# A change to a kernel

A Trainium2 kernel in raw Bass. Each change is traced through the code before it is run; then its result is given, and at the end why.

## The inputs

From the reference program:

~~~python
D_MODEL = 2048
BATCH = 1
SEQ = 512
DEPTH = 1
DEC_BATCH = 1
DEC_SEQ = 32
PAST_LEN = 512
CHUNK = 64
MIX_WIDTH = D_MODEL
A_DK = 64
A_DV = 2 * A_DK
A_HEADS = (MIX_WIDTH // 2) // A_DV
B_DH = 64
B_HEADS = (MIX_WIDTH // 2) // B_DH
B_KV_HEADS = B_HEADS // 4
B_GROUP = B_HEADS // B_KV_HEADS
WINDOW = 128
WINDOW_CHUNKS = WINDOW // CHUNK
D_FF = ((11 * D_MODEL // 4) + 127) // 128 * 128
CONV_W = 3
Q_BLOCK = 128
EPS = 1e-6
NEG = -1e30
A_QW = A_HEADS * 2 * A_DK
A_KW = A_HEADS * 2 * A_DK
A_VW = A_HEADS * A_DV
B_QW = B_HEADS * B_DH
B_KW = B_KV_HEADS * B_DH
B_VW = B_KV_HEADS * B_DH
IN_WIDTH = A_QW + A_KW + A_VW + B_QW + B_KW + B_VW
IN_SPLITS = [A_QW, A_QW + A_KW, A_QW + A_KW + A_VW, A_QW + A_KW + A_VW + B_QW,
             A_QW + A_KW + A_VW + B_QW + B_KW]
kernel_name = 'hybrid_diffattn_sinkswa_convffn_stream'
~~~

The reference program's inputs, by name, type and shape:

~~~text
x_prompt: float32 [1, 512, 2048]
x_sample: float32 [1, 32, 2048]
cache_a_k: float32 [1, 1, 512, 8, 128]
cache_a_v: float32 [1, 1, 512, 8, 128]
cache_b_k: float32 [1, 1, 128, 4, 64]
cache_b_v: float32 [1, 1, 128, 4, 64]
state_conv: float32 [1, 1, 2, 11264]
c_prompt: float32 [1, 2048]
c_sample: float32 [1, 2048]
w_mod: float32 [1, 2048, 12288]
b_mod: float32 [1, 12288]
g_attn: float32 [1, 2048]
w_in: float32 [1, 2048, 4608]
lambda_q1: float32 [1, 64]
lambda_k1: float32 [1, 64]
lambda_q2: float32 [1, 64]
lambda_k2: float32 [1, 64]
subln_g: float32 [1, 128]
sinks: float32 [1, 16]
w_out: float32 [1, 2048, 2048]
g_ffn: float32 [1, 2048]
w_up: float32 [1, 2048, 11264]
conv_w: float32 [1, 3, 11264]
conv_b: float32 [1, 11264]
w_down: float32 [1, 5632, 2048]
g_final: float32 [2048]
~~~

## The kernel

This version passes the check below. Parts that the changes do not touch are left out, as marked.

~~~python
from contextlib import ExitStack
import concourse.bass as bass
from concourse import mybir
F32 = mybir.dt.float32
F32R = mybir.dt.float32r
ALU = mybir.AluOpType
ACT = mybir.ActivationFunctionType
AX = mybir.AxisListType
P = 128
D = 2048
KT = D // P
TP, TS = 512, 32
T = TP + TS
QT = TP // P
# ... lines 15 to 17 left out
BLK = 8
CW = BLK * P
NR = 4
NW = 4
PAST = 512
CHUNK = 64
A_HEADS, A_DK, A_DV = 8, 64, 128
# ... lines 25 to 27 left out
DFF = 5632
FT = DFF // P
GRP = 4
NG = FT // GRP
EPS = 1e-6
LAMBDA_INIT = 0.2
NEG_LARGE = -2.0 ** 110
LOWEST = -3.0e38
ZSLABS = 36
ZH = 2 * ZSLABS
OH = 2 * KT
MOD_FIRST = 4
# ... lines 40 to 46 stand in the diff
def slope_b(h):
    return 2.0 ** (-8.0 * (h + 1) / B_HEADS)
SLABS = [(x, h) for h in range(A_HEADS) for x in "qkv"]
# ... lines 50 to 52 left out
SLAB_OF = {x: s for s, x in enumerate(SLABS)}
# ... lines 54 to 65 left out
    for u, first in ((0, 54), (1, 56), (2, 58), (4, 66), (5, 68), (6, 70)):
# ... lines 67 to 99 left out
def pv_blocks(t):
# ... lines 101 to 109 left out
    first = (P, 0, 0, [(129 * e, P, "new", 0, 64 * e, 64, 64 * e, P * e) for e in range(2)])
# ... lines 111 to 116 left out
for _k, (_hf, _p, _n, _t, _x) in enumerate(SLOTS):
    if _k and SLOTS[_k - 1][3] is not None and has_out(SLOTS[_k - 1][3]):
        BANK6.append(("p", SLOTS[_k - 1][3]))
    if _x:
        BANK6.append(("x",) + _x)
USE6 = {x: n + 1 for n, x in enumerate(BANK6)}
OUTS = [t for t in range(len(TURNS)) if has_out(t)]
OUT_COUNT = {t: n + 1 for n, t in enumerate(OUTS)}
OUT_A = {t: n + 1 for n, t in enumerate([t for t in OUTS if is_a(t)])}
OUT_B = {t: n + 1 for n, t in enumerate([t for t in OUTS if not is_a(t)])}
# ... lines 127 to 133 stand in the diff
    if _hf + 2 < ZH + OH:
        STREAM.append(("w", _hf + 2))
RAW_OF = {x: r for r, x in enumerate(STREAM)}
# ... lines 137 to 141 left out
LOADED = {}
_count = [0] * NR
for _r, _x in enumerate(STREAM):
    _count[_r % NR] += 16 * (chunk_dmas(_x[1]) if _x[0] == "w" else 1)
# ... lines 146 to 152 stand in the diff
F_BANKS = (0, 6, 4)
def build(nc, A, O):
    w_in, w_out, w_mod = A["w_in"][0], A["w_out"][0], A["w_mod"][0]
    w_up, w_down = A["w_up"][0], A["w_down"][0]
    scratch = nc.dram_tensor("x_transposed", (KT, P, T), F32, kind="Internal").ap()
    ctx = ExitStack()
    with ctx:
        def on(stack, name, shape, dt=F32):
            return stack.enter_context(nc.sbuf_tensor(name, shape, dt))
# ... lines 162 to 170 stand in the diff
        mod = on(ctx, "mod", [P, MOD_TILES, 2])
        cs = on(ctx, "cs", [P, KT, 2])
        ident = on(ctx, "ident", [P, P])
        ones = on(ctx, "ones", [P, P])
        tiny = on(ctx, "tiny", [P, 16])
        sinks = on(ctx, "sinks", [P, B_HEADS])
        stats = on(ctx, "stats", [P, 4, 20])
# ... lines 178 to 184 stand in the diff
        x_hi = on(ctx, "x_hi", [P, KT, T], F32R)
# ... lines 186 to 193 stand in the diff
        zq = [on(st1, f"zq{i}", [P, T]) for i in range(2)]
        zk = [on(st1, f"zk{i}", [P, T]) for i in range(2)]
        zv = on(st1, "zv", [P, T])
# ... lines 197 to 210 left out
        gsub = on(st1, "gsub", [P, P])
# ... lines 212 to 224 left out
        st3.close()
        ps = ctx.enter_context(nc.psum_tensor("ps", [P, 8, 512], F32))
        psw = ps[:, :, :].rearrange("p b n -> p (b n)")
        def bank(b, n=1):
            return psw[:, 512 * b:512 * (b + n)]
        G = [bank(0), bank(1)]
# ... lines 231 to 237 stand in the diff
        sq_ok, ss_ok, sd_ok, rs_ok = sem("sq_ok"), sem("ss_ok"), sem("sd_ok"), sem("rs_ok")
        m_used, m_late, mod_ok = sem("m_used"), sem("m_late"), sem("mod_ok")
        n_mul, n_aff, n_hi, x_ok = sem("n_mul"), sem("n_aff"), sem("n_hi"), sem("x_ok")
        act_own, dve_own, pool_own = sem("act_own"), sem("dve_own"), sem("pool_own")
        s_hi, s_lo = sem("s_hi"), sem("s_lo")
        g_done, g_free = sem("g_done"), sem("g_free")
        lam_dot, lam_exp, small_ok = sem("lam_dot"), sem("lam_exp"), sem("small_ok")
        tab_ok = sem("tab_ok")
        t_score, t_ttr, t_exp, t_comb = sem("t_score"), sem("t_ttr"), sem("t_exp"), sem("t_comb")
        b6_done, b6_free = sem("b6_done"), sem("b6_free")
        t_pv, t_o, t_rstd, t_on_a, t_on_b = sem("t_pv"), sem("t_o"), sem("t_rstd"), sem("t_on_a"), sem("t_on_b")
        t_ot, t_otev = sem("t_ot"), sem("t_otev")
        st_k, st_v, ld_pk, ld_pv = sem("st_k"), sem("st_v"), sem("ld_pk"), sem("ld_pv")
        xr = [sem(f"xr{i}") for i in range(4)]
        u_done, u_ev, c_gate, c_val, c_silu, y_mul, y_hi_ok, y_ok = (
            sem(x) for x in ("u_done", "u_ev", "c_gate", "c_val", "c_silu", "y_mul", "y_hi_ok", "y_ok"))
        d_done, d_ev = sem("d_done"), sem("d_ev")
        f_mul, f_t, f_eva, f_evd, store = sem("f_mul"), sem("f_t"), sem("f_eva"), sem("f_evd"), sem("store")
        uc_t, uc_ev = sem("uc_t"), sem("uc_ev")
        ld_sub, st_win, st_conv = sem("ld_sub"), sem("st_win"), sem("st_conv")
        ext_ok, cv_ok = sem("ext_ok"), sem("cv_ok")
        block = ctx.enter_context(nc.Block())
        def w_in_cols(s):
# ... lines 261 to 264 left out
            if x == "q":
                head = 2 * B_GROUP * m + (i - A_HEADS) % 4
                return [(base + B_DH * head, B_DH), (base + B_DH * (head + B_GROUP), B_DH)]
# ... lines 268 to 295 stand in the diff
                elif x[1] < ZH:
                    s, half = x[1] // 2, x[1] % 2
                    at = 0
                    for c0, n in w_in_cols(s):
                        src = w_in[1024 * half:1024 * half + 1024, c0:c0 + n]
                        sp.dma_start(dst[:, :, at:at + n], src.rearrange("(k p) n -> p k n", p=P)
                                     ).then_inc(ld_raw[slot], 16)
                        at += n
                else:
                    n, half = (x[1] - ZH) // 2, x[1] % 2
                    if half == 0:
                        sp.dma_start(dst, w_out[0:1024, P * n:P * n + P].rearrange("(k p) n -> p k n", p=P)
                                     ).then_inc(ld_raw[slot], 16)
                    else:
                        for u in range(2):
                            for m in range(2):
                                r0 = 1024 + 512 * m + 256 * u
                                src = w_out[r0:r0 + 256, P * n:P * n + P]
                                sp.dma_start(dst[64 * u:64 * u + 64, 4 * m:4 * m + 4, :],
                                             src.rearrange("(i p) n -> p i n", p=64)
                                             ).then_inc(ld_raw[slot], 16)
            def up(c, nth, j, k, base):
                slot = c % NR
                sp.wait_ge(s_lo, nth - NR + 1)
                sp.dma_start(w_raw[slot][:, :].rearrange("p (k n) -> p k n", n=P),
                             w_up[1024 * k:1024 * k + 1024, bass.ds(base + P * j, P)]
                             .rearrange("(k p) n -> p k n", p=P)).then_inc(ld_raw[slot], 16)
            def down(c, nth, g, n0_):
                slot = c % NR
                sp.wait_ge(s_lo, nth - NR + 1)
                sp.dma_start(w_raw[slot][:, :].rearrange("p (k n) -> p k n", n=256),
                             w_down[bass.ds(g * (GRP * P), GRP * P), P * n0_:P * n0_ + 256]
# ... lines 328 to 342 stand in the diff
                sp.dma_start(O["y_p"][0, :, 512 * q:512 * q + 512].rearrange("(t p) n -> p t n", p=P),
                             y_nat[:, 0:QT, 512 * q:512 * q + 512]).then_inc(store, 16)
                sp.dma_start(O["y_s"][0, :, 512 * q:512 * q + 512],
                             y_nat[0:TS, QT, 512 * q:512 * q + 512]).then_inc(store, 16)
            sp.wait_ge(store, 16 * 8)
        @block.gpsimd
        def _(pool):
            own = [0]
            def step(ins):
                own[0] += 1
                ins.then_inc(pool_own, 1)
                pool.wait_ge(pool_own, own[0])
            pool.memset(ones[:, :], 1.0).then_inc(consts, 1)
            step(pool.memset(ident[:, :], 0.0))
            pool.affine_select(out=ident[:, :], in_=ident[:, :], compare_op=ALU.not_equal, fill=1.0, base=0,
# ... lines 358 to 363 stand in the diff
                if item == "p":
                    return
                if item == "s":
                    lo = 0 if ki < A_HEADS else P - TS
                    for x, b, sm in (("v", v_nat[ki % 2], st_v), ("k", k_nat, st_k)):
                        if ki < A_HEADS:
                            dst = O[f"a{x}_s"][0, 0, :, ki, :]
                        else:
                            m = ki - A_HEADS
                            dst = O[f"b{x}_s"][0, 0, lo:, 2 * m:2 * m + 2, :].rearrange("t h d -> t (h d)")
                        pool.dma_start(dst, b[0:TS, 4 * P:5 * P]).then_inc(sm, 16)
                elif ki < A_HEADS:
                    dst = O[f"a{item}_p"][0, 0, :, ki, :].rearrange("(t p) d -> p t d", p=P)
                    pool.dma_start(dst, buf[:, 0:512].rearrange("p (t d) -> p t d", d=P)).then_inc(sem_, 16)
                else:
                    m = ki - A_HEADS
                    dst = O[f"b{item}_p"][0, 0, :, 2 * m:2 * m + 2, :].rearrange("t h d -> t (h d)")
# ... lines 381 to 452 left out
            for r in range(4):
                dst = O["conv_p" if r < 2 else "conv_s"][0, 0, r % 2, :].rearrange("(j p) -> j p", p=P)
                pool.dma_start(dst, u_rows[0:2 * FT, r, :]).then_inc(st_conv, 16)
# ... lines 456 to 458 left out
        def _(act):
            own = [0]
            def step(ins):
                own[0] += 1
# ... lines 463 to 470 stand in the diff
            act.dma_start(rows[2 * KT:3 * KT, GT, :], tiled(A["g_final"])).then_inc(ld_rows, 16)
            for i in range(3):
                act.dma_start(rows[0:2 * FT, CONV_W + i, :], tiled(A["conv_w"][0, i])).then_inc(ld_rows, 16)
            act.dma_start(rows[0:2 * FT, CONV_B, :], tiled(A["conv_b"][0])).then_inc(ld_rows, 16)
            for i in range(2):
                act.dma_start(rows[0:2 * FT, STATE + i, :], tiled(A["state_conv"][0, 0, i])).then_inc(ld_rows, 16)
# ... lines 477 to 494 stand in the diff
                    act.wait_ge(x_ok, KT * 2 * n + kt - 1)
                for a, c, g in ((0, TP, 0), (TP, TS, 1)):
                    ins = act.activation(h[:, a:a + c], src[:, a:a + c], ACT.Identity,
                                         bias=mod[:, shift_row + kt, g:g + 1],
# ... lines 499 to 518 stand in the diff
                    act.wait_ge(b6_done, USE6[("p", pt)])
                    if pv_blocks(pt)[0][0] == P:
                        n = P * len(pv_blocks(pt)[0][3])
                        act.activation(probsT[:, 0:n], B6[:, 0:n], ACT.Copy).then_inc(b6_free, 1)
                    else:
                        act.activation(probsT[:, 0:P], B6[:, 0:P], ACT.Copy)
                        act.activation(probsT[0:TS, P:P + TS], B6[0:TS, P:P + TS], ACT.Copy).then_inc(b6_free, 1)
# ... lines 526 to 531 left out
                if t is not None:
                    act.wait_ge(t_ttr, t + 1)
                    st = stats[:, t % 4, :]
# ... lines 535 to 643 left out
            for kt in range(0, KT, 2):
                act.wait_ge(f_t, kt + 1)
                b = F_BANKS[kt % 3]
                act.activation(y_nat[:, 0:QT, P * kt:P * kt + P],
                               bank(b)[:, :].rearrange("p (t n) -> p t n", n=P), ACT.Copy)
                act.activation(y_nat[0:TS, QT, P * kt:P * kt + P], bank(b + 1)[0:TS, 0:P], ACT.Copy
                               ).then_inc(f_eva, 1)
        @block.vector
        def _(dve):
            own = [0]
            def step(ins):
# ... lines 655 to 668 stand in the diff
                    return
                step(dve.tensor_tensor(sq, x[:, kt, :], x[:, kt, :], ALU.mult))
                ins = dve.tensor_tensor(acc, acc, sq, ALU.add)
                if kt == KT - 1:
# ... lines 673 to 694 stand in the diff
            def normalise(n, x, t, h, rstd):
                def mul(kt):
                    dve.tensor_tensor(t[kt % 2], x[:, kt, :], rstd, ALU.mult).then_inc(n_mul, 1)
                mul(0)
                for kt in range(KT):
                    if kt + 1 < KT:
                        mul(kt + 1)
# ... lines 702 to 719 stand in the diff
                buf = zq[i % 2] if x == "q" else zk[i % 2] if x == "k" else zv
                a, n = HALF[hf % 2]
                ins = dve.tensor_scalar(buf[:, a:a + n], G[hf % 2][:, 0:n], SCALE if x == "q" else 1.0, None, ALU.mult)
                j = hf - MOD_FIRST
                if 0 <= j < MOD_TILES - MOD_EARLY:
                    tile = MOD_EARLY + j
                    ins = dve.tensor_scalar(mod[:, tile, :], G[hf % 2][:, H0:H0 + 2], cols[:, BT, tile:tile + 1], None,
                                            ALU.add)
                ins.then_inc(g_free, 1)
            def softmax_max(t):
# ... lines 730 to 732 left out
                st, sb, segs = stats[:, t % 4, :], scores[t % 2], segments(t)
# ... lines 734 to 737 left out
                for np_, pc, sc, n, tc, e, _q, _k, c in segs:
                    first = LOWEST if is_a(t) else sinks[0:np_, head(e):head(e) + 1]
# ... lines 740 to 772 left out
            for k, (hf, part, parts, t, item) in enumerate(SLOTS):
# ... lines 774 to 791 left out
                if hf is None:
                    for kt in TAIL_SPLITS[k - TAIL]:
                        dve.wait_ge(n_hi, KT + kt + 1)
                        dve.tensor_tensor(x_lo[:, kt, :], oT[:, kt, :], x_hi[:, kt, :].bitcast(F32), ALU.subtract
                                          ).then_inc(x_ok, 1)
                if t is not None and has_out(t):
                    combine(t)
                if pt is not None and is_a(pt):
                    dve.wait_ge(t_rstd, OUT_A[pt])
# ... lines 801 to 807 stand in the diff
                                                   scalar=mod[:, gate + n, g:g + 1], in1=x1[:, n, a:a + m],
                                                   op0=ALU.mult, op1=ALU.add)
                return ins
            for hf in range(ZH, ZH + OH):
                if hf + 2 < FC0:
# ... lines 813 to 817 left out
                gated(n, h, G[h], GT_A).then_inc(g_free, 1)
                if h:
                    dve.wait_ge(g_free, hf + 1)
# ... lines 821 to 831 stand in the diff
                ins = dve.memset(ext[x][:, 0:2], 0.0)
            ins.then_inc(d_ev, 4)
            def conv(x, J, done):
                tile = J + FT * x
                dve.tensor_copy(ext[x][:, TP + 2:TP + 4], cols[:, STATE:STATE + 2, bass.ds(tile, 1)]
# ... lines 837 to 841 left out
                dve.tensor_scalar(cv[x][:, :], ext[x][:, 2:T + 4], w(2), cols[:, CONV_B, bass.ds(tile, 1)],
                                  ALU.mult, ALU.add).then_inc(cv_ok, 1)
# ... lines 844 to 852 left out
            def hidden(J, par, jj, f, has_down, last):
# ... lines 854 to 873 left out
                for a, n, g in ((0, TP, 0), (TP, TS, 1)):
                    ins = dve.tensor_tensor(y_lo[par][:, jj, a:a + n], cv[1][:, a + 2 * g:a + 2 * g + n],
# ... lines 876 to 886 left out
            for n in range(8):
                if n >= 2:
                    lo_ffn((LAST_DOWN + n, None))
                for q in range(4 * (n % 2), 4 * (n % 2) + 4):
                    down_out(q, n // 2, GRP * (NG - 1) + n // 2)
                    if q % 2:
                        dve.wait_ge(d_ev, 4 + 8 * (GRP * (NG - 1) + n // 2) + q + 1)
                        add_square(4 * (n // 2) + q // 2, x1, cv[0][:, 0:T], cv[1][:, 0:T])
            inverse(2, ext[0][:, 0:T])
            for kt in range(KT):
                if kt >= 2:
                    dve.wait_ge(f_t, kt - 1)
                dve.scalar_tensor_tensor(out=cv[kt % 2][:, 0:T], in0=x1[:, kt, :], scalar=cols[:, GT, 2 * KT + kt:2 * KT + kt + 1],
                                         in1=ext[0][:, 0:T], op0=ALU.mult, op1=ALU.mult).then_inc(f_mul, 1)
                if kt >= 2 and kt % 2 == 0 or kt == KT - 1:
                    for o in ([kt - 1] if kt < KT - 1 else [kt]):
                        dve.wait_ge(f_t, o + 1)
                        b = F_BANKS[o % 3]
                        dve.tensor_copy(y_nat[:, 0:QT, P * o:P * o + P],
                                        bank(b)[:, :].rearrange("p (t n) -> p t n", n=P))
# ... lines 907 to 940 stand in the diff
                return pe.matmul(out[:, 0:n], lo_w, hi_x, start=False, stop=last)
            def late_mod(j, hf):
                for part in range(2):
                    x = ("mod", j, part)
                    raw = RAW_OF[x] % NR
                    pe.wait_ge(ld_raw[raw], LOADED[x])
                    for k in range(BLK):
                        mm = pe.matmul(G[hf % 2][:, H0:H0 + 2], w_raw[raw][:, P * k:P * k + P], cs[:, BLK * part + k, :],
                                       start=(part == 0 and k == 0), stop=(part == 1 and k == BLK - 1))
                mm.then_inc(m_late, 1)
            def tiles(hf, kts):
                s, h = hf // 2, hf % 2
                a, n = HALF[h]
                for kt in kts:
                    c = 2 * s + kt // BLK
                    if kt == 0:
                        if hf >= 2:
                            pe.wait_ge(g_free, hf - 1)
# ... lines 959 to 965 stand in the diff
                    mm = products(G[h], n, w_hi[c % NW][:, w], w_lo[c % NW][:, w], x_hi[:, kt, a:a + n],
                                  x_lo[:, kt, a:a + n], kt == 0, kt == KT - 1)
                    if kt == KT - 1:
                        mm.then_inc(g_done, 1)
            def z_ready(ki_or_qi, what):
                pe.wait_ge(g_free, 2 * SLAB_OF[(what, ki_or_qi)] + 2)
            def score(t):
# ... lines 973 to 978 left out
                for np_, pc, _sc, _n, _tc, e, q0, keys, _c in segments(t):
                    r = slice(64 * e, 64 * e + 64)
                    for src, k0, n in keys:
# ... lines 982 to 984 left out
                        mm = pe.matmul(S[t % 2][0:np_, pc:pc + n], zq[qi % 2][r, q0:q0 + np_], kk, start=True, stop=True)
# ... lines 986 to 1023 left out
            def kv_item(ki, x):
# ... lines 1025 to 1029 left out
                elif x == "s":
                    pe.transpose(B6[0:TS, 0:P], zv[:, TP:T], ident[:, :])
                    mm = pe.transpose(B6[0:TS, P:2 * P], zk[ki % 2][:, TP:T], ident[:, :])
                elif x == "p":
                    pe.wait_ge(ld_pk, 16 * (ki + 1))
                    for t in range(4 if ki < A_HEADS else 1):
                        mm = pe.transpose(B6[:, P * t:P * t + P], past_k[:, P * t:P * t + P], ident[:, :])
                else:
                    for t in range(0 if ki < A_HEADS else 3, QT):
                        mm = pe.transpose(B6[:, P * t:P * t + P], zk[ki % 2][:, P * t:P * t + P], ident[:, :])
                mm.then_inc(b6_done, 1)
            for k, (hf, part, parts, t, item) in enumerate(SLOTS):
# ... lines 1042 to 1055 left out
                if hf is not None:
                    tiles(hf, range(n * part + n // 2, n * part + n))
            for hf in range(ZH, ZH + OH):
                tiles(hf, range(KT))
            sum_squares(1, n2[1])
# ... lines 1061 to 1067 stand in the diff
                        pe.wait_ge(u_ev, J * 4 + (2 * x + h - 3))
                    for kt in range(KT):
                        c = f[0] + 2 * x + kt // BLK
                        if kt % BLK == 0 and h == 0:
                            lo_ready((c, f[1]))
                        if isinstance(J, int) and J == 0 and x == 0 and h == 0:
                            pe.wait_ge(x_ok, 2 * KT + kt + 1)
                        w = slice(P * (kt % BLK), P * (kt % BLK) + P)
                        mm = products(bank(2 * x + h), n, w_hi[c % NW][:, w], w_lo[c % NW][:, w], x_hi[:, kt, a:a + n],
                                      x_lo[:, kt, a:a + n], kt == 0, kt == KT - 1)
                    mm.then_inc(u_done, 1)
            def down(Jd, f, par):
                for q in range(8):
                    c, nn, h = f[0] + q // 4, q % 4 // 2, q % 2
                    if q % 4 == 0:
                        lo_ready((c, f[1]))
                    pe.wait_ge(d_ev, Jd * 8 + (q + 1))
                    a, n = HALF[h]
                    for kt in range(GRP):
                        w = slice(256 * kt + P * nn, 256 * kt + P * nn + P)
                        mm = products(bank(4 + q % 4), n, w_hi[c % NW][:, w], w_lo[c % NW][:, w], y_hi[par][:, kt, a:a + n],
                                      y_lo[par][:, kt, a:a + n], kt == 0, kt == GRP - 1)
                    mm.then_inc(d_done, 1)
# ... lines 1091 to 1131 left out
def kernel(**inputs):
# ... lines 1133 to 1136 left out
    arrays, A, O = {}, {}, {}
# ... lines 1138 to 1140 left out
        A[name] = nc.dram_tensor(f"in_{name}", a.shape, mybir.dt.from_np(a.dtype), kind="ExternalInput").ap()
    for name, shape in _OUTS:
        O[name] = nc.dram_tensor(f"out_{name}", shape, F32, kind="ExternalOutput").ap()
# ... lines 1144 to 1146 left out
~~~

## The check

Each version is built for the chip and then run in the instruction-level simulator with its race detector on. The run must end, and the outputs must be finite and agree with the reference within bounds. A version can fail by a data race, a semaphore race, a deadlock, NaN or inf, wrong values, a read of memory that it has not written, or a refusal by the build. The simulator fills memory that was never written with NaN and refuses most reads of bytes that still belong to an earlier tile.

## Change 1, to the kernel above

~~~diff
--- before.py
+++ after.py
@@ -40,7 +40,12 @@
 MOD_EARLY = 32
 MOD_TILES = 96
 SH_A, SC_A, GT_A, SH_F, SC_F, GT_F = range(0, MOD_TILES, KT)
-MR = 4
+EG = 512
+EGT = EG // P
+E_GROUPS = MOD_EARLY // EGT
+EK = CW // EG
+EPG = KT // EK
+EC = E_GROUPS * EPG
 TAB = 640
 def slope_a(h):
     return 2.0 ** (-8.0 * (h + 1) / A_HEADS)
@@ -127,7 +132,13 @@
 def prev_out(k, back):
     t = SLOTS[k - back][3] if k >= back else None
     return t if t is not None and has_out(t) else None
-STREAM = [("w", 0), ("w", 1)]
+X_AT = 8
+SUM_AT = X_AT + KT + 2
+LAG = NW
+NORM_AT = {32 + 2 * k if k < 4 else 40 + 2 * (k - 4) if k < 8 else 56 + 2 * (k - 8): k for k in range(12)}
+def early_tile(g):
+    return (SC_A if g % 2 else SH_A) + EGT * (g // 2)
+STREAM = [("e", _e) for _e in range(EC)] + [("w", 0), ("w", 1)]
 for _hf in range(ZH + OH):
     if MOD_FIRST <= _hf < MOD_FIRST + MOD_TILES - MOD_EARLY:
         STREAM += [("mod", _hf - MOD_FIRST, 0), ("mod", _hf - MOD_FIRST, 1)]
@@ -146,7 +157,8 @@
     LOADED[_x] = _count[_r % NR]
 FFN_RAW = list(_count)
 FC0 = ZH + OH
-assert len(STREAM) % NR == FC0 % NR == 0
+SC0 = EC + FC0
+assert len(STREAM) % NR == FC0 % NR == EC % NR == 0
 LOOP_CHUNKS = 2 * GRP * 6
 LAST_DOWN = 4 * GRP + LOOP_CHUNKS * (NG - 1) // 2
 ROW_COUNTS = [2 * KT, MOD_TILES, 3 * KT] + [2 * FT] * 6
@@ -162,9 +174,6 @@
         def sem(name):
             return ctx.enter_context(nc.semaphore(name))
         w_raw = [on(ctx, f"w_raw{i}", [P, CW]) for i in range(NR)]
-        early = ExitStack()
-        x_nat = [on(early, f"x_nat{i}", [P, D]) for i in range(QT)]
-        early.close()
         w_hi = [on(ctx, f"w_hi{i}", [P, CW], F32R) for i in range(NW)]
         w_lo = [on(ctx, f"w_lo{i}", [P, CW], F32R) for i in range(NW)]
         cols = on(ctx, "cols", [P, 9, P])
@@ -178,7 +187,7 @@
         eps, minus_half, neg_lam = tiny[:, 0:1], tiny[:, 1:2], tiny[:, 2:3]
         CT, BT, GT, CONV_W, CONV_B, STATE = 0, 1, 2, 3, 6, 7
         early = ExitStack()
-        wm = [on(early, f"wm{i}", [P, KT, 256]) for i in range(MR)]
+        x_nat = [on(early, f"x_nat{i}", [P, D]) for i in range(QT + 1)]
         early.close()
         y_nat = on(early, "y_nat", [P, QT + 1, D])
         early.close()
@@ -186,8 +195,12 @@
         x_lo = on(ctx, "x_lo", [P, KT, T], F32R)
         st0 = ExitStack()
         xT = on(st0, "xT", [P, KT, T])
-        x_nat.append(on(st0, "x_nat_sample", [P, D]))
-        n0 = [on(st0, f"n0_{x}", [P, T]) for x in ("sq", "acc", "rstd", "t0", "t1", "h0", "h1")]
+        n0_sq = [on(st0, f"n0_sq{i}", [P, T]) for i in range(2)]
+        n0_acc, n0_rstd = on(st0, "n0_acc", [P, T]), on(st0, "n0_rstd", [P, T])
+        lam = [on(st0, f"lambda{i}", [P, A_DK]) for i in range(4)]
+        c_parts = on(st0, "c_parts", [P, KT, 4], F32R)
+        mod_rows = [on(st0, f"mod_rows{i}", [P, EG]) for i in range(2)]
+        pair = on(st0, "pair", [P, 2])
         rows = on(st0, "rows", [P, 9, P])
         st0.close()
         st1 = ExitStack()
@@ -231,7 +244,9 @@
         S = [bank(2, 2), bank(4, 2)]
         B6, B7 = bank(6), bank(7)
         ld_x, ld_rows, ld_small, scratch_out = sem("ld_x"), sem("ld_rows"), sem("ld_small"), sem("scratch_out")
-        ld_m = [sem(f"ld_m{i}") for i in range(MR)]
+        ld_c, c_hi, c_lo = sem("ld_c"), sem("c_hi"), sem("c_lo")
+        e_ev, e_t, e_tev = sem("e_ev"), sem("e_t"), sem("e_tev")
+        sq_mul, sq_add = sem("sq_mul"), sem("sq_add")
         ld_raw = [sem(f"ld_raw{i}") for i in range(NR)]
         consts, rows_t, rows_ev, cs_ok = sem("consts"), sem("rows_t"), sem("rows_ev"), sem("cs_ok")
         xt_t, xt_ev = sem("xt_t"), sem("xt_ev")
@@ -268,28 +283,24 @@
             return [(base + B_HEADS * B_DH + (256 if x == "v" else 0) + P * m, P)]
         @block.sync
         def _(sp):
-            for t in range(QT):
-                sp.dma_start(x_nat[t][:, :], A["x_prompt"][0, P * t:P * t + P, :]).then_inc(ld_x, 16)
-            sp.dma_start(x_nat[QT][0:TS, :], A["x_sample"][0]).then_inc(ld_x, 16)
-            for c in range(MOD_EARLY // 2):
-                if c == 6:
+            for r, x in enumerate(STREAM):
+                slot = r % NR
+                if r == SUM_AT + 2:
                     sp.wait_ge(xt_ev, KT)
                     sp.dma_start(scratch.rearrange("k p t -> p k t"), xT[:, :, :]).then_inc(scratch_out, 16)
-                if c >= MR:
-                    sp.wait_ge(m_used, c - MR + 1)
-                sp.dma_start(wm[c % MR][:, :, :],
-                             w_mod[:, 256 * c:256 * c + 256].rearrange("(k p) n -> p k n", p=P)
-                             ).then_inc(ld_m[c % MR], 16)
-            for r, x in enumerate(STREAM):
-                slot = r % NR
                 if r >= NR:
                     old = STREAM[r - NR]
-                    if old[0] == "w":
-                        sp.wait_ge(s_lo, old[1] + 1)
+                    if old[0] != "mod":
+                        sp.wait_ge(s_lo, old[1] + 1 + (EC if old[0] == "w" else 0))
                     else:
                         sp.wait_ge(m_late, old[1] + 1)
                 dst = w_raw[slot][:, :].rearrange("p (k n) -> p k n", n=P)
-                if x[0] == "mod":
+                if x[0] == "e":
+                    c0, r0 = P * early_tile(x[1] // EPG), EK * P * (x[1] % EPG)
+                    sp.dma_start(w_raw[slot][:, :].rearrange("p (k n) -> p k n", n=EG),
+                                 w_mod[r0:r0 + EK * P, c0:c0 + EG].rearrange("(k p) n -> p k n", p=P)
+                                 ).then_inc(ld_raw[slot], 16)
+                elif x[0] == "mod":
                     c0 = P * (MOD_EARLY + x[1])
                     src = w_mod[1024 * x[2]:1024 * x[2] + 1024, c0:c0 + P]
                     sp.dma_start(dst, src.rearrange("(k p) n -> p k n", p=P)).then_inc(ld_raw[slot], 16)
@@ -328,15 +339,15 @@
                              .rearrange("(k p) n -> p k n", p=P)).then_inc(ld_raw[slot], 16)
             for j in range(GRP):
                 for n in range(4):
-                    up(4 * j + n, FC0 + 4 * j + n, j, n % 2, DFF * (n // 2))
+                    up(4 * j + n, SC0 + 4 * j + n, j, n % 2, DFF * (n // 2))
             with sp.Fori(0, NG - 1) as i:
                 for jj in range(GRP):
                     for n in range(4):
-                        up(6 * jj + n, i * 24 + (FC0 + 16 + 6 * jj + n), (i + 1) * GRP + jj, n % 2, DFF * (n // 2))
+                        up(6 * jj + n, i * 24 + (SC0 + 16 + 6 * jj + n), (i + 1) * GRP + jj, n % 2, DFF * (n // 2))
                     for n in range(2):
-                        down(6 * jj + 4 + n, i * 24 + (FC0 + 16 + 6 * jj + 4 + n), i, 4 * jj + 2 * n)
+                        down(6 * jj + 4 + n, i * 24 + (SC0 + 16 + 6 * jj + 4 + n), i, 4 * jj + 2 * n)
             for n in range(8):
-                down(n, FC0 + 16 + 24 * (NG - 1) + n, NG - 1, 2 * n)
+                down(n, SC0 + 16 + 24 * (NG - 1) + n, NG - 1, 2 * n)
             for q in range(4):
                 sp.wait_ge(f_eva, 2 * (q + 1))
                 sp.wait_ge(f_evd, 2 * (q + 1))
@@ -358,6 +369,17 @@
                                pattern=[[-1, P]], channel_multiplier=1).then_inc(consts, 1)
             pool.memset(eps, EPS).then_inc(consts, 1)
             pool.memset(minus_half, -0.5).then_inc(consts, 1)
+            pool.wait_ge(consts, 4)
+            pool.tensor_tensor(pair[0:4, :], ident[0:4, 0:2], ident[0:4, 2:4], ALU.add).then_inc(consts, 1)
+            for kt in range(KT):
+                pool.wait_ge(xt_ev, kt + 1)
+                if kt >= 2:
+                    pool.wait_ge(sq_add, max(1, kt - 2))
+                pool.tensor_tensor(n0_sq[kt % 2][:, :], xT[:, kt, :], xT[:, kt, :], ALU.mult).then_inc(sq_mul, 1)
+            pool.wait_ge(scratch_out, 16)
+            pool.wait_ge(rs_ok, 1)
+            for kt in range(KT):
+                pool.tensor_tensor(xT[:, kt, :], xT[:, kt, :], n0_rstd[:, :], ALU.mult).then_inc(n_mul, 1)
             def natural(ki, item):
                 sem_, buf = (st_v, v_nat[ki % 2]) if item == "v" else (st_k, k_nat)
                 pool.wait_ge(b6_free, USE6[("x", ki, item)])
@@ -463,8 +485,8 @@
                 ins.then_inc(act_own, 1)
                 act.wait_ge(act_own, own[0])
             tiled = lambda a: a.rearrange("(k p) -> k p", p=P)
-            act.dma_start(rows[0:KT, 0, :], tiled(A["c_prompt"][0])).then_inc(ld_rows, 16)
-            act.dma_start(rows[KT:2 * KT, 0, :], tiled(A["c_sample"][0])).then_inc(ld_rows, 16)
+            act.dma_start(rows[0:KT, 0, :], tiled(A["c_prompt"][0])).then_inc(ld_c, 16)
+            act.dma_start(rows[KT:2 * KT, 0, :], tiled(A["c_sample"][0])).then_inc(ld_c, 16)
             act.dma_start(rows[0:MOD_TILES, BT, :], tiled(A["b_mod"][0])).then_inc(ld_rows, 16)
             act.dma_start(rows[0:KT, GT, :], tiled(A["g_attn"][0])).then_inc(ld_rows, 16)
             act.dma_start(rows[KT:2 * KT, GT, :], tiled(A["g_ffn"][0])).then_inc(ld_rows, 16)
@@ -477,18 +499,19 @@
             bc = lambda a: a.partition_broadcast(P).rearrange("p a n -> p (a n)")
             act.dma_start(sinks[:, :], bc(A["sinks"])).then_inc(ld_small, 16)
             for i, x in enumerate(("q1", "k1", "q2", "k2")):
-                act.dma_start(n0[2 + i][:, 0:A_DK], bc(A[f"lambda_{x}"])).then_inc(ld_small, 16)
+                act.dma_start(lam[i][:, :], bc(A[f"lambda_{x}"])).then_inc(ld_small, 16)
+            for t in range(QT):
+                act.dma_start(x_nat[t][:, :], A["x_prompt"][0, P * t:P * t + P, :]).then_inc(ld_x, 16)
+            act.dma_start(x_nat[QT][0:TS, :], A["x_sample"][0]).then_inc(ld_x, 16)
             act.wait_ge(rows_ev, 1)
             act.activation(cs[:, :, :].rearrange("p k g -> p g k"),
                            cols[:, CT, 0:2 * KT].rearrange("p (g k) -> p g k", g=2), ACT.Silu).then_inc(cs_ok, 1)
-            for kt in range(KT):
-                act.wait_ge(xt_t, kt + 1)
-                act.activation(xT[:, kt, :], bank(2 * (kt % 2), 2)[:, 0:T], ACT.Copy).then_inc(xt_ev, 1)
-            act.wait_ge(lam_dot, 2)
-            act.activation(tiny[:, 4:6], tiny[:, 6:8], ACT.Exp).then_inc(lam_exp, 1)
+            act.wait_ge(cs_ok, 1)
+            act.activation(c_parts[:, :, 0:2], cs[:, :, :], ACT.Copy).then_inc(c_hi, 1)
+            act.wait_ge(consts, 5)
             def root(n, dst):
                 act.wait_ge(ss_ok, n + 1)
-                act.activation(dst, bank(4, 2)[:, 0:T], ACT.Sqrt, bias=eps, scale=1.0 / D).then_inc(sd_ok, 1)
+                act.activation(dst, bank(4 if n else 0, 2)[:, 0:T], ACT.Sqrt, bias=eps, scale=1.0 / D).then_inc(sd_ok, 1)
             def affine(n, kt, src, h, scale_row, shift_row):
                 act.wait_ge(n_mul, KT * n + kt + 1)
                 if kt >= 2:
@@ -499,20 +522,57 @@
                                          scale=mod[:, scale_row + kt, g:g + 1])
                 step(ins)
                 act.activation(x_hi[:, kt, :], h[:, 0:T], ACT.Copy).then_inc(n_hi, 1)
-            act.wait_ge(consts, 4)
-            root(0, n0[2][:, :])
-            act.wait_ge(mod_ok, 1)
-            for kt in range(KT):
-                affine(0, kt, n0[3 + kt % 2], n0[5 + kt % 2], SC_A, SH_A)
             def hi(c, raw, count):
                 act.wait_ge(ld_raw[raw], count)
                 act.activation(w_hi[c % NW][:, :], w_raw[raw][:, :], ACT.Copy).then_inc(s_hi, 1)
             def hi_early(c):
                 if c >= NW:
                     act.wait_ge(g_done, 2 * ((c - NW) // 2) + 2)
+                else:
+                    act.wait_ge(m_used, EC - NW + c + 1)
                 hi(c, RAW_OF[("w", c)] % NR, LOADED[("w", c)])
+            def group_out(g):
+                act.wait_ge(m_used, EPG * (g + 1))
+                if g >= 2:
+                    act.wait_ge(e_t, g - 1)
+                act.activation(mod_rows[g % 2][0:4, :], bank(7 - g % 2)[0:4, :], ACT.Copy).then_inc(e_ev, 1)
+            def scale_shift(kt):
+                act.wait_ge(n_mul, kt + 1)
+                act.wait_ge(mod_ok, kt // EGT + 1)
+                for a, c, g in ((0, TP, 0), (TP, TS, 1)):
+                    ins = act.activation(xT[:, kt, a:a + c], xT[:, kt, a:a + c], ACT.Identity,
+                                         bias=mod[:, SH_A + kt, g:g + 1], scale=mod[:, SC_A + kt, g:g + 1])
+                ins.then_inc(n_aff, 1)
+            def h_hi(kt):
+                act.wait_ge(n_aff, kt + 1)
+                act.activation(x_hi[:, kt, :], xT[:, kt, :], ACT.Copy).then_inc(n_hi, 1)
+            for e in range(EC):
+                if e >= NW:
+                    act.wait_ge(m_used, e - NW + 1)
+                hi(e, e % NR, LOADED[("e", e)])
+                if e % EPG == LAG - 1 and e >= EPG:
+                    group_out(e // EPG - 1)
+                kt = e - X_AT - LAG + 1
+                if 0 <= kt < KT:
+                    act.wait_ge(xt_t, kt + 1)
+                    act.activation(xT[:, kt, :], bank(2 * (kt % 2), 2)[:, 0:T], ACT.Copy).then_inc(xt_ev, 1)
+                if e == X_AT:
+                    act.wait_ge(lam_dot, 2)
+                    act.activation(tiny[:, 4:6], tiny[:, 6:8], ACT.Exp).then_inc(lam_exp, 1)
+                if e == SUM_AT + LAG:
+                    root(0, n0_rstd[:, :])
+                if e in NORM_AT:
+                    scale_shift(NORM_AT[e])
+                if e - 1 in NORM_AT:
+                    h_hi(NORM_AT[e - 1])
             hi_early(0)
             hi_early(1)
+            group_out(E_GROUPS - 1)
+            for kt in range(len(NORM_AT), KT):
+                scale_shift(kt)
+                if kt > len(NORM_AT):
+                    h_hi(kt - 1)
+            h_hi(KT - 1)
             for k, (hf, part, parts, t, item) in enumerate(SLOTS):
                 pt, pp = prev_out(k, 1), prev_out(k, 2)
                 if pt is not None and is_a(pt):
@@ -655,14 +715,14 @@
                 own[0] += 1
                 ins.then_inc(dve_own, 1)
                 dve.wait_ge(dve_own, own[0])
-            dve.wait_ge(rows_t, len(ROW_COUNTS))
-            for i, n in enumerate(ROW_COUNTS):
+            def row_out(i):
+                n = ROW_COUNTS[i]
+                dve.wait_ge(rows_t, i + 1)
                 dve.tensor_copy(cols[:, i, 0:n], psw[:, 2048 + P * i:2048 + P * i + n]).then_inc(rows_ev, 1)
-            dve.wait_ge(ld_small, 80)
-            for i in range(2):
-                a, b = n0[2 + 2 * i], n0[3 + 2 * i]
-                dve.tensor_tensor_reduce(a[:, 0:A_DK], a[:, 0:A_DK], b[:, 0:A_DK], 1.0, 0.0, ALU.mult, ALU.add,
-                                         tiny[:, 6 + i:7 + i]).then_inc(lam_dot, 1)
+            row_out(0)
+            dve.wait_ge(c_hi, 1)
+            dve.tensor_tensor(c_parts[:, :, 2:4], cs[:, :, :], c_parts[:, :, 0:2].bitcast(F32), ALU.subtract
+                              ).then_inc(c_lo, 1)
             def add_square(kt, x, sq, acc):
                 if kt == 0:
                     step(dve.tensor_tensor(acc, x[:, 0, :], x[:, 0, :], ALU.mult))
@@ -673,22 +733,12 @@
                     ins.then_inc(sq_ok, 1)
                 else:
                     step(ins)
-            for kt in range(KT):
-                dve.wait_ge(xt_ev, kt + 1)
-                add_square(kt, xT, n0[0][:, :], n0[1][:, :])
-            dve.wait_ge(lam_exp, 1)
-            step(dve.tensor_tensor(tiny[:, 3:4], tiny[:, 5:6], tiny[:, 4:5], ALU.subtract))
-            step(dve.tensor_scalar(neg_lam, tiny[:, 3:4], -LAMBDA_INIT, None, ALU.add))
-            def scales(row, g_row):
+            def scales(row, g_row, count):
                 for g in range(2):
-                    ins = dve.scalar_tensor_tensor(out=mod[:, row:row + KT, g], in0=mod[:, row:row + KT, g], scalar=1.0,
-                                                   in1=cols[:, GT, g_row:g_row + KT], op0=ALU.add, op1=ALU.mult)
+                    ins = dve.scalar_tensor_tensor(out=mod[:, row:row + count, g], in0=mod[:, row:row + count, g],
+                                                   scalar=1.0, in1=cols[:, GT, g_row:g_row + count],
+                                                   op0=ALU.add, op1=ALU.mult)
                 ins.then_inc(mod_ok, 1)
-            dve.wait_ge(m_used, MOD_EARLY // 2)
-            for g in range(2):
-                ins = dve.tensor_tensor(mod[:, 0:MOD_EARLY, g], B7[:, g:2 * MOD_EARLY:2], cols[:, BT, 0:MOD_EARLY], ALU.add)
-            step(ins)
-            scales(SC_A, 0)
             def inverse(n, x):
                 dve.wait_ge(sd_ok, n + 1)
                 step(dve.reciprocal(x, x))
@@ -702,18 +752,62 @@
                     dve.wait_ge(n_hi, KT * 2 * n + kt + 1)
                     dve.tensor_tensor(x_lo[:, kt, :], h[kt % 2], x_hi[:, kt, :].bitcast(F32), ALU.subtract
                                       ).then_inc(x_ok, 1)
-            inverse(0, n0[2][:, :])
-            normalise(0, xT, [n0[3][:, :], n0[4][:, :]], [n0[5][:, :], n0[6][:, :]], n0[2][:, :])
-            dve.wait_ge(scratch_out, 16)
-            dve.wait_ge(ld_sub, 16)
-            dve.tensor_scalar(gsub[:, :], gsub[:, :], 1.0 - LAMBDA_INIT, None, ALU.mult).then_inc(small_ok, 1)
-            dve.wait_ge(small_ok, 1)
             def lo(c, raw, nth):
                 dve.wait_ge(s_hi, nth + 1)
                 dve.tensor_tensor(w_lo[c % NW][:, :], w_raw[raw][:, :], w_hi[c % NW][:, :].bitcast(F32), ALU.subtract
                                   ).then_inc(s_lo, 1)
+            def group_mod(g):
+                t0 = early_tile(g)
+                dve.wait_ge(e_t, g + 1)
+                for st in range(2):
+                    ins = dve.tensor_tensor(mod[:, t0:t0 + EGT, st], bank(5)[:, 2 * t0 + st:2 * (t0 + EGT):2],
+                                            cols[:, BT, t0:t0 + EGT], ALU.add)
+                ins.then_inc(e_tev, 1)
+                if g % 2:
+                    dve.wait_ge(e_tev, g + 1)
+                    scales(t0, t0 - SC_A, EGT)
+            def h_lo(kt):
+                dve.wait_ge(n_hi, kt + 1)
+                dve.tensor_tensor(x_lo[:, kt, :], xT[:, kt, :], x_hi[:, kt, :].bitcast(F32), ALU.subtract
+                                  ).then_inc(x_ok, 1)
+            for e in range(EC):
+                lo(e, e % NR, e)
+                if e == 4:
+                    for i in range(1, len(ROW_COUNTS)):
+                        row_out(i)
+                if e == 5:
+                    dve.wait_ge(ld_small, 80)
+                    for i in range(2):
+                        a, b = lam[2 * i], lam[2 * i + 1]
+                        dve.tensor_tensor_reduce(a[:, :], a[:, :], b[:, :], 1.0, 0.0, ALU.mult, ALU.add,
+                                                 tiny[:, 6 + i:7 + i]).then_inc(lam_dot, 1)
+                if e == X_AT + 2:
+                    dve.wait_ge(lam_exp, 1)
+                    step(dve.tensor_tensor(tiny[:, 3:4], tiny[:, 5:6], tiny[:, 4:5], ALU.subtract))
+                    step(dve.tensor_scalar(neg_lam, tiny[:, 3:4], -LAMBDA_INIT, None, ALU.add))
+                kt = e - X_AT - LAG
+                if 1 <= kt < KT:
+                    dve.wait_ge(sq_mul, kt + 1)
+                    if kt > 1:
+                        dve.wait_ge(sq_add, kt - 1)
+                    ins = dve.tensor_tensor(n0_acc[:, :], n0_sq[0][:, :] if kt == 1 else n0_acc[:, :],
+                                            n0_sq[kt % 2][:, :], ALU.add)
+                    ins.then_inc(sq_ok if kt == KT - 1 else sq_add, 1)
+                if e == SUM_AT + LAG:
+                    dve.wait_ge(sd_ok, 1)
+                    dve.reciprocal(n0_rstd[:, :], n0_rstd[:, :]).then_inc(rs_ok, 1)
+                if e % EPG == LAG + 2 and e >= EPG:
+                    group_mod(e // EPG - 1)
+                if e - 1 in NORM_AT:
+                    h_lo(NORM_AT[e - 1])
+            group_mod(E_GROUPS - 1)
+            for kt in range(len(NORM_AT), KT):
+                h_lo(kt)
+            dve.wait_ge(ld_sub, 16)
+            dve.tensor_scalar(gsub[:, :], gsub[:, :], 1.0 - LAMBDA_INIT, None, ALU.mult).then_inc(small_ok, 1)
+            dve.wait_ge(small_ok, 1)
             def lo_early(c):
-                lo(c, RAW_OF[("w", c)] % NR, c)
+                lo(c, RAW_OF[("w", c)] % NR, EC + c)
             def z_out(hf):
                 dve.wait_ge(g_done, hf + 1)
                 x, i = SLABS[hf // 2]
@@ -801,7 +895,7 @@
                     n = pv_blocks(pt)[0][0]
                     dve.scalar_tensor_tensor(out=o_norm[0:n, 0:P], in0=o_raw[0:n, :], scalar=stats[0:n, pt % 4, 19:20],
                                              in1=gsub[0:n, :], op0=ALU.mult, op1=ALU.mult).then_inc(t_on_a, 1)
-            scales(SC_F, KT)
+            scales(SC_F, KT, KT)
             def gated(n, h, b, gate):
                 for a, m, g in PIECES[h]:
                     ins = dve.scalar_tensor_tensor(out=x1[:, n, a:a + m], in0=b[:, a - HALF[h][0]:a - HALF[h][0] + m],
@@ -821,11 +915,11 @@
                     add_square(n, x1, n2[0][:, :], n2[1][:, :])
             def lo_ffn(f):
                 n, i = f
-                lo(n, n % NR, FC0 + n if i is None else i * LOOP_CHUNKS + (FC0 + n))
+                lo(n, n % NR, SC0 + n if i is None else i * LOOP_CHUNKS + (SC0 + n))
             lo_ffn((0, None))
             lo_ffn((1, None))
             inverse(1, n2[2][:, :])
-            dve.wait_ge(mod_ok, 2)
+            dve.wait_ge(mod_ok, KT // EGT + 1)
             normalise(1, x1, [cv[0][:, 0:T], cv[1][:, 0:T]], [ext[0][:, 0:T], ext[1][:, 0:T]], n2[2][:, :])
             dve.wait_ge(x_ok, 3 * KT)
             for x in range(2):
@@ -907,34 +1001,60 @@
                         dve.tensor_copy(y_nat[0:TS, QT, P * o:P * o + P], bank(b + 1)[0:TS, 0:P]).then_inc(f_evd, 1)
         @block.tensor
         def _(pe):
-            pe.wait_ge(consts, 2)
-            pe.wait_ge(ld_rows, 16 * 12)
-            for i, n in enumerate(ROW_COUNTS):
+            def row(i):
+                n = ROW_COUNTS[i]
                 pe.transpose(psw[:, 2048 + P * i:2048 + P * i + n], rows[0:n, i, :], ident[0:n, 0:n]).then_inc(rows_t, 1)
-            pe.wait_ge(ld_x, 16 * (QT + 1))
-            for kt in range(KT):
-                if kt >= 2:
-                    pe.wait_ge(xt_ev, kt - 1)
-                b = bank(2 * (kt % 2), 2)
-                for t in range(QT):
-                    pe.transpose(b[:, P * t:P * t + P], x_nat[t][:, P * kt:P * kt + P], ident[:, :])
-                pe.transpose(b[:, TP:T], x_nat[QT][0:TS, P * kt:P * kt + P], ident[0:TS, 0:TS]).then_inc(xt_t, 1)
+            pe.wait_ge(consts, 5)
+            pe.wait_ge(ld_c, 32)
+            row(0)
             def sum_squares(n, acc):
                 pe.wait_ge(sq_ok, n + 1)
-                pe.matmul(bank(4), ones[:, :], acc[:, 0:TP], start=True, stop=True)
-                pe.matmul(bank(5)[:, 0:TS], ones[:, :], acc[:, TP:T], start=True, stop=True).then_inc(ss_ok, 1)
-            pe.wait_ge(cs_ok, 1)
-            for c in range(MOD_EARLY // 2):
-                if c == 10:
-                    pe.wait_ge(rows_ev, 9)
-                    sum_squares(0, n0[1])
-                pe.wait_ge(ld_m[c % MR], 16 * (c // MR + 1))
-                for j in range(2):
-                    col = 2 * (2 * c + j)
-                    for kt in range(KT):
-                        mm = pe.matmul(B7[:, col:col + 2], wm[c % MR][:, kt, P * j:P * j + P], cs[:, kt, :],
-                                       start=(kt == 0), stop=(kt == KT - 1))
+                b = 4 if n else 0
+                pe.matmul(bank(b), ones[:, :], acc[:, 0:TP], start=True, stop=True)
+                pe.matmul(bank(b + 1)[:, 0:TS], ones[:, :], acc[:, TP:T], start=True, stop=True).then_inc(ss_ok, 1)
+            def group_columns(g):
+                pe.wait_ge(e_ev, g + 1)
+                if g:
+                    pe.wait_ge(e_tev, g)
+                for t in range(EGT):
+                    col = 2 * (early_tile(g) + t)
+                    mm = pe.matmul(bank(5)[:, col:col + 2], mod_rows[g % 2][0:4, P * t:P * t + P], pair[0:4, :],
+                                   start=True, stop=True)
+                mm.then_inc(e_t, 1)
+            pe.wait_ge(c_lo, 1)
+            for e in range(EC):
+                g, first = e // EPG, e % EPG == 0
+                if first and g >= 2:
+                    pe.wait_ge(e_ev, g - 1)
+                if e == EPG:
+                    pe.wait_ge(rows_ev, len(ROW_COUNTS))
+                pe.wait_ge(s_lo, e + 1)
+                for k in range(EK):
+                    kt = EK * (e % EPG) + k
+                    for part in (w_hi, w_lo):
+                        mm = pe.matmul(bank(7 - g % 2)[0:4, :], c_parts[:, kt, :], part[e % NW][:, EG * k:EG * k + EG],
+                                       start=(kt == 0 and part is w_hi), stop=(kt == KT - 1 and part is w_lo))
                 mm.then_inc(m_used, 1)
+                if e == 3:
+                    pe.wait_ge(ld_rows, 16 * 10)
+                    for i in range(1, len(ROW_COUNTS)):
+                        row(i)
+                kt = e - X_AT
+                if 0 <= kt < KT:
+                    if kt == 0:
+                        pe.wait_ge(ld_x, 16 * (QT + 1))
+                    if kt >= 2:
+                        pe.wait_ge(xt_ev, kt - 1)
+                    b = bank(2 * (kt % 2), 2)
+                    for t in range(QT):
+                        pe.transpose(b[:, P * t:P * t + P], x_nat[t][:, P * kt:P * kt + P], ident[:, :])
+                    pe.transpose(b[:, TP:T], x_nat[QT][0:TS, P * kt:P * kt + P], ident[0:TS, 0:TS]).then_inc(xt_t, 1)
+                if e == SUM_AT + 2:
+                    pe.wait_ge(xt_ev, KT)
+                    sum_squares(0, n0_acc)
+                if e % EPG == LAG and e >= EPG:
+                    group_columns(g - 1)
+            group_columns(E_GROUPS - 1)
             def products(out, n, hi_w, lo_w, hi_x, lo_x, first, last):
                 pe.matmul(out[:, 0:n], hi_w, hi_x, start=first, stop=False)
                 pe.matmul(out[:, 0:n], hi_w, lo_x, start=False, stop=False)
@@ -959,7 +1079,7 @@
                         if MOD_FIRST <= hf < MOD_FIRST + MOD_TILES - MOD_EARLY:
                             late_mod(hf - MOD_FIRST, hf)
                     if kt % BLK == 0 and h == 0:
-                        pe.wait_ge(s_lo, c + 1)
+                        pe.wait_ge(s_lo, EC + c + 1)
                     if hf in (0, ZH):
                         pe.wait_ge(x_ok, (KT if hf else 0) + kt + 1)
                     w = slice(P * (kt % BLK), P * (kt % BLK) + P)
@@ -1061,7 +1181,7 @@
             pe.wait_ge(g_free, ZH + OH)
             def lo_ready(f):
                 n, i = f
-                pe.wait_ge(s_lo, FC0 + n + 1 if i is None else i * LOOP_CHUNKS + (FC0 + n + 1))
+                pe.wait_ge(s_lo, SC0 + n + 1 if i is None else i * LOOP_CHUNKS + (SC0 + n + 1))
             def up(J, f, x):
                 for h, (a, n) in enumerate(HALF):
                     if not isinstance(J, int) or J:
~~~

### Trace

1. Hunks in order.
- Constants: EG=512, EGT=4, E_GROUPS=32/4=8, EK=1024/512=2, EPG=8, EC=64; X_AT=8, SUM_AT=26, LAG=4. `NORM_AT` has keys 32..46 step 2 (k 0..7) and 56..62 (k 8..11).
- STREAM gains 64 "e" chunks; SC0=EC+FC0.
- `x_nat` moves to the early overlay; wm goes. st0 gains n0_sq, n0_acc, n0_rstd, lam, c_parts, mod_rows and pair.
- Semaphores ld_c, c_hi, c_lo, e_ev, e_t, e_tev, sq_mul and sq_add are added; ld_m goes.
- SP: "e" loads into w_raw; the scratch store moves to r==28.
- Pool: pair, the squares, and the xT multiply in place.
- ACT: x loads, c_parts high, the 64-chunk loop, scale_shift, h_hi.
- DVE: row_out, c_parts low, group_mod, h_lo, the lo counts.
- PE: row, group_columns, the early matmuls (banks 7/6), transposes (banks 0..3), sums (banks 0/1).

2. Stream counts. EC%4=0, so slot e%4 equals `RAW_OF` mod NR, and `len(STREAM)` keeps its residue. SP r=4 waits `s_lo` 1; r=64 has old ("e",60) and waits 61; an old ("w",0) waits 65. DVE lo numbers are e, EC+c and SC0+n, and PE waits `EC + c + 1`. These agree. LOADED adds 16 per "e", matching one DMA.

3. Does w_hi get overwritten early? `act.wait_ge(m_used, e - NW + 1)`: e=4 waits 1, e=63 waits 60. `hi_early(0)` waits 61, which is chunk 60, the last user of slot 0; c=1 waits 62. w_lo follows through s_hi. Closed.

4. Values. c_parts columns are high c (two), then low c (two). The matmul gives [4,512] over K=2048 with start at kt=0/w_hi and stop at kt=15/w_lo. pair has ones at rows 0,2 (column 0) and 1,3 (column 1), so group_columns sums the parts and transposes to [128,2]. Tile g=1 starts at 16 and g=7 at 28. `bank(5)[:, 2*t0+st:...:2]` yields four values, matching mod[:, t0:t0+4, st]. Each start in bank 5 clears bits, not data, as the Trainium skill says, and no accumulation is open there. Values are right.

5. Group pipeline. Group 0: PE ends at e=7, ACT group_out at e=11 (m_used 8), PE columns at e=12 (e_ev 1), DVE group_mod at e=14 (e_t 1). PE e=16 waits e_ev 1 before reusing bank 7. Group 3 finishes at DVE e=38, giving mod_ok 2, and ACT needs that at e=40. Group 5 gives 3 at e=54 for e=56. Group 7 gives 4 after the loop, before scale_shift(12) can pass. The later wait is 16//4+1=5. No cycle here. Bank 5 columns are ordered by `pe.wait_ge(e_tev, g)`.

6. xT. PE writes kt at e=kt+8; ACT copies at e=kt+11. PE e=10 waits xt_ev 1, which ACT e=11 supplies, and its hi(11) needs only m_used 8. At the last trip, PE e=23 waits xt_ev 14, supplied at ACT e=24, whose hi needs m_used 21. Closed.

7. Squares. Pool kt=2 rewrites n0_sq[0] after sq_add 1 (DVE kt=1 read both); kt=3 needs 1; kt=4 needs 2, DVE's kt=2 read. Last, kt=15 waits 13, DVE's read of n0_sq[1] at kt=13. DVE guards n0_acc with `sq_add, kt - 1`. sq_ok rises at e=27; PE sums at e=28; ACT root at e=30; DVE reciprocal at e=30 raises rs_ok. Closed by those waits.

8. Does Pool's in-place multiply race the scratch store? `pool.wait_ge(scratch_out, 16)` precedes it; SP issues the store at r=28 after xt_ev 16. DVE's dropped scratch_out wait is covered through Pool's n_mul, ACT's n_hi and x_ok. ACT scale_shift waits n_mul, h_hi waits n_aff, h_lo waits n_hi.

9. Space and overlays. x_nat is 5*8192=40960 bytes, the same as y_nat. It lies where x_hi (34816) and the start of x_lo follow. PE's last x_nat read is transpose 16; ACT waited xt_t 16 at e=26 before the first x_hi write at e=33, and x_lo comes after n_hi. st0 falls from 62848 to about 53512 bytes. The gsub load and its waits are left out, so they stay unjudged.

10. Rows. ld_c has 2 DMAs, ld_rows has 10: b_mod, three gains, three conv_w, conv_b, two states. PE's 32 and 160 match. Addresses 2048+128*i put rows 0..3 in bank 4, 4..7 in bank 5, and 8 in bank 6. PE e=8 waits rows_ev 9 before group 1 writes bank 6. That closes reuse after the copies.

11. Are the copies themselves apart from the transposes? Before, DVE waited `rows_t, len(ROW_COUNTS)`, nine, before any read. Now `dve.wait_ge(rows_t, i + 1)` stands per row. Row 0 is alone: rows 1..8 come at PE e=3, after c_lo, hence after rows_ev 1. For rows 1..8, PE runs `for i in range(1, len(ROW_COUNTS)): row(i)` with no wait between. When rows_t reaches 2, DVE may read bank 4 columns 128..223 while PE writes row 2 into bank 4 columns 256..303, and row 3 next. In bank 5, rows_t 5 frees the copy of row 4 while rows 5, 6 and 7 are still being written. Both use all 128 partitions.

12. Could another wait order them? DVE reaches row_out(1) after lo(4), which needs s_hi 5; ACT's hi(4) needs m_used 1. None of that follows PE's row(2). PE's rows wait only ld_rows and its own e=3 matmuls, which need s_lo 4. So DVE's lo(4) can run during PE's four 512-column matmuls, leaving DVE waiting at rows_t just as the transposes start. If chunk 4 lands late, PE may finish first, but no semaphore says so. The Trainium skill's PSUM page says a TensorE write and a VectorE read in one bank and quadrant collide even at disjoint columns, and asks for guarding by bank.

13. Remaining PSUM: ACT reads bank 7 while PE fills bank 6, and alternately; xT uses two bank pairs; sums follow xt_ev 16. PE's hf=0 waits all sixteen x_ok, so later users of banks 0..7 come after the early reads.

14. Weighing: counts, values and the deadlock paths close. The fault standing is the rows phase, where PE transposes and DVE copies share banks 4 and 5 with the old nine-count barrier removed. It is met near e=4, before any output. Overlap depends on timing, while the lack of order holds on every schedule. The forecast is a PSUM bank conflict; the doubt is whether the transposes finish before DVE arrives in a check that judges by time.

Verdict before the run: it fails with a data race (chance of passing: 38 in 100).

### Result

The version failed with a data race.

~~~text
PsumBankConflict: PSUM bank conflict (core 0): DVE READ(ps) and the earlier PE WRITE(ps) both use PSUM bank 4, partitions 0-31, and nothing orders them: the earlier instruction is PE instruction #20 and engine DVE is only synchronized with PE instructions through #18.
Prior Instruction I-7484 :  PE Matmult out=[dt.float32@ps_set+2432:[[4096, 128], [1, 88]]] in=[dt.float32@ident_set:[[128, 88], [1, 88]], dt.float32@rows_set+384:[[1152, 88], [1, 128]]] start_tensor_calc=True stop_tensor_calc=True is_transpose=True tile_size=(128, 128) tile_position=(0, 0)  update:S[rows_t]++1
Current Instruction I-3690 : DVE TensorCopy wait:S[rows_t]>=2 out=[dt.float32@cols_set+128:[[1152, 128], [1, 96]]] in=[dt.float32@ps_set+2176:[[4096, 128], [1, 96]]]  update:S[rows_ev]++1
~~~

## Trying a fix

Step 11 found this fault. PE instruction #20 is its row 2 transpose into bank 4 at 2432; the DVE copy of row 1 at 2176 waits only for `rows_t` 2, which #18 supplies. Rows 1 to 8 must all finish before the first of their copies.

~~~diff
--- before.py
+++ after.py
@@ -718,5 +718,5 @@
             def row_out(i):
                 n = ROW_COUNTS[i]
-                dve.wait_ge(rows_t, i + 1)
+                dve.wait_ge(rows_t, len(ROW_COUNTS) if i else 1)
                 dve.tensor_copy(cols[:, i, 0:n], psw[:, 2048 + P * i:2048 + P * i + n]).then_inc(rows_ev, 1)
             row_out(0)
~~~

Row 0 stays early, and PE starts row 1 only after `c_lo`, so after that copy. Copies 1 to 8 now wait for all nine transposes, clearing banks 4, 5 and 6. PE issues these after its e=3 matmuls, which need `s_lo` 4, already raised when DVE reaches `row_out(1)`, so no cycle arises. Counts and space stay the same. The remaining risk is a later hidden fault, chiefly the `gsub` load, whose waits are left out. Chance of passing: 80 in 100.

The patched version passed the check.

The patched version passed in the simulator and was not run on a chip. The patch cures the fault. Two points in the try's cause need correction: "its row 2 transpose" is row 3's, since 2432 is 2048 + 3 * 128; and "must all finish" is too strong, since row 1's copy needs only bank 4's transposes, rows 1 to 3. The nine-count gives up overlap of bank 4's copies with transposes into banks 5 and 6.

## Why change 1 failed

A TensorE write and a VectorE read in one bank and quadrant must be ordered even at disjoint columns, by the Trainium skill's PSUM page. Before the change, one wait for the full `rows_t` count stood before every copy. The full count suffices because each of the nine transposes adds one to `rows_t` when it completes, so a count of nine means that all nine have written.

A chip can be harmed too: the PSUM page measures `PSUM_COLLISION` and wrong reads for such a pair. Whether this pair overlaps in time on a chip is not run.

The trace in hindsight. Step 11 decided it, and step 12 showed that no other wait orders the pair. The doubt in step 14, whether the transposes finish before DVE arrives, is settled: the message objects that "nothing orders them". Step 9 left the gsub load open because its lines are left out; the patched version passes without touching it, which settles it for the simulator only. The bank 5 overlap in step 11 is the same fault, and the one changed wait covers it.

To carry over. When a change replaces one wait for a whole batch of PE transposes with a wait per transpose, check which outputs share a PSUM bank: the reader needs an order against every later write into that bank and quadrant, not just the one whose columns it reads.
